# A change to a kernel

A Trainium2 kernel in raw Bass. Each change is traced through the code before it is run; then its result is given, and at the end why.

## The inputs

From the reference program:

~~~python
D_MODEL = 1024
BATCH = 1
SEQ = 256
DEPTH = 2
DEC_BATCH = 8
DEC_SEQ = 8
PAST_LEN = 2048
PAGE_SIZE = 128
MIX_WIDTH = D_MODEL
GLA_HEADS = 4
GLA_WIDTH = MIX_WIDTH // 2
GLA_DV = GLA_WIDTH // GLA_HEADS
GLA_DK = GLA_DV // 2
GLA_KW = GLA_HEADS * GLA_DK
GLA_RANK = 16
GLA_GATE_NORM = 16.0
GDN_HEADS = 4
GDN_WIDTH = MIX_WIDTH - GLA_WIDTH
GDN_DK = GDN_WIDTH // GDN_HEADS
GDN_DV = GDN_DK
CONV_W = 4
CHUNK = 64
PEER_HEADS = 8
PEER_QDIM = 256
PEER_HALF = PEER_QDIM // 2
N_KEYS = 128
N_EXPERTS = N_KEYS * N_KEYS
PEER_TOPK = 16
PEER_BLOCK = 256
PLE_DIM = 256
EPS = 1e-6
SPLIT_SIZES = (GLA_KW, GLA_KW, GLA_WIDTH, GLA_WIDTH, GLA_RANK, 3 * GDN_WIDTH, GDN_WIDTH, GDN_HEADS, GDN_HEADS)
IN_WIDTH = sum(SPLIT_SIZES)
kernel_name = 'hybrid_gla_gdn_peer_step'
~~~

The reference program's inputs, by name, type and shape:

~~~text
x_prompt: float32 [1, 256, 1024]
x_sample: float32 [8, 8, 1024]
state_gla: float32 [2, 8, 4, 64, 128]
state_gdn: float32 [2, 8, 4, 128, 128]
state_conv: float32 [2, 8, 3, 1536]
p_prompt: float32 [2, 1, 256, 256]
p_sample: float32 [2, 8, 8, 256]
norm_mix: float32 [2, 1024]
w_in: float32 [2, 1024, 3608]
w_gla_up: float32 [2, 16, 256]
b_gla_gate: float32 [2, 256]
gla_norm: float32 [2, 128]
conv_w: float32 [2, 4, 1536]
gdn_a_log: float32 [2, 4]
gdn_dt_bias: float32 [2, 4]
gdn_norm: float32 [2, 128]
w_out: float32 [2, 1024, 1024]
norm_ffn: float32 [2, 1024]
w_peer_q: float32 [2, 1024, 2048]
peer_sub_keys: float32 [2, 8, 2, 128, 128]
peer_u: float32 [2, 16384, 1024]
peer_v: float32 [2, 16384, 1024]
norm_ple: float32 [2, 1024]
w_ple_gate: float32 [2, 1024, 1024]
b_ple_gate: float32 [2, 1024]
w_ple_proj: float32 [2, 256, 1024]
norm_final: float32 [1024]
~~~

## The kernel

This version passes the check below. Parts that the changes do not touch are left out, as marked.

~~~python
from contextlib import ExitStack
import concourse.bass as bass
from concourse import mybir
F32 = mybir.dt.float32
U32 = mybir.dt.uint32
ALU = mybir.AluOpType
ACT = mybir.ActivationFunctionType
AX = mybir.AxisListType.X
P = 128
EPS = 1e-6
GATE_NORM = 16.0
LOWEST = -3.0e38
TILES = 3
# ... lines 14 to 16 left out
TOPK = 16
G = 8
WCOLS = 256
RING = 5
BANK = 512
def hybrid_trunk(nc, x_prompt, x_sample, state_gla, state_gdn, state_conv, p_prompt, p_sample,
# ... lines 23 to 26 left out
    DEPTH, NB, HG, DK, DV = state_gla.shape
    HD = state_gdn.shape[2]
    SEQ, D = x_prompt.shape[1:]
# ... lines 30 to 32 left out
    KD = D // P
    NEXP = peer_u.shape[1]
    HP, NK = peer_sub_keys.shape[1], peer_sub_keys.shape[3]
# ... lines 36 to 49 left out
    STEPS = [HP, HP, HP // 2]
    NSTEP = sum(STEPS)
# ... lines 52 to 60 left out
    with ctx:
# ... lines 62 to 64 left out
        xn = sb("xn", [P, TILES, D])
        aT = sb("aT", [P, KD, TILES * P])
        wring = sb("wring", [P, RING, KD, WCOLS])
        par_rows = sb("par_rows", [P, P])
        par = sb("par", [P, 76])
        PAR_MIX, PAR_FFN, PAR_PLE, PAR_CONV, PAR_GLA, PAR_GDN, PAR_BG = 0, 8, 16, 24, 72, 73, 74
        gain_row = sb("gain_row", [P, D])
        bias_row = gain_row[0:1, :]
# ... lines 73 to 75 left out
        ones = sb("ones", [P, P])
# ... lines 77 to 88 left out
        ssq = sb("ssq", [P, 4])
        rstd = sb("rstd", [P, 4])
# ... lines 91 to 120 left out
        def view(off, *dims, rows=P):
            n = 1
            for d in dims:
                n *= d
            assert off + n <= ARENA, (off, dims)
            v = arena[0:rows, off:off + n]
            if len(dims) == 2:
                v = v.rearrange("p (a b) -> p a b", b=dims[1])
            elif len(dims) == 3:
                v = v.rearrange("p (a b c) -> p a b c", b=dims[1], c=dims[2])
            return v
# ... lines 132 to 185 left out
        SUM_BANK = [(6, 7, 6), (7, 7, 6)]
        OUT_UNITS = [(0, m) for m in range(4)] + [(i, m) for m in range(4) for i in (1, 2)]
        LAST_UNIT = [3, 10, 11]
        MIX_BANK = (3, 7, 6)
# ... lines 190 to 195 stand in the diff
        keys_n = view(0, 2 * HP, P)
        qT = view(26112, 2, TILES * P)
        scores = view(16384, NSTEP, 2, NK)
        keysT = view(21504, 2 * HP, NK)
        diag = view(23552, G, P)
        onehot = view(24576, 2, TOPK, TOPK)
        cand = view(25088, TOPK, TOPK)
        cand2 = view(25344, TOPK * TOPK)
# ... lines 204 to 209 stand in the diff
        HEADS = [1, 2, 3, 4, 5, 6, 7, 0]
        POS = {hd: n for n, hd in enumerate(HEADS)}
        pe_beside, act_beside, dve_beside = {}, {}, {}
        for n_, hd_ in enumerate(HEADS[2:]):
            a_ = 4 * n_
# ... lines 215 to 220 left out
        for i_ in range(2):
            b_ = PER_TILE * (i_ + 1)
            dve_beside[b_] = [("add", i_)]
            act_beside[b_ + 1] = [("square", i_)]
            dve_beside[b_ + 2] = [("mean", i_)]
            act_beside[b_ + 2] = [("root", i_)]
            dve_beside[b_ + 3] = [("scale", i_)]
            pe_beside[b_ + 3, 1] = [("turn", i_)]
            act_beside[b_ + 5] = [("turn", i_)]
            for m_, at_ in enumerate((6, 7, 10, 11)):
                pe_beside[b_ + at_, 0] = [("embed", i_, m_, 0)]
# ... lines 232 to 237 stand in the diff
            return ps[:, 4 + m if i == 2 else 6 + m % 2, 0:WCOLS]
        def emb_of(i, m):
            if i == 2:
                return ps[:, 2 + m // 2, WCOLS * (m % 2):WCOLS * (m % 2 + 1)]
            return ps[:, 6 + m % 2, WCOLS:2 * WCOLS]
        def score_of(i):
            return ps[:, 2 + i // 2, 256 * (i % 2):256 * (i % 2) + 2 * NK]
        def bank(n, rows=P, cols=BANK):
            return ps[0:rows, n, 0:cols]
        def heads(n, rows=P, cols=P):
            return ps[0:rows, n, 0:NH * P].rearrange("p (a b) -> p a b", b=P)[:, :, 0:cols]
        def sem(name):
            return ctx.enter_context(nc.semaphore(name))
# ... lines 251 to 256 stand in the diff
            layer_sems.append(sem(name))
            return layer_sems[-1]
# ... lines 259 to 264 left out
        rows_loaded = lsem("rows_loaded")
# ... lines 266 to 270 left out
        par_ready = lsem("par_ready")
        pT_ready = lsem("pT_ready")
        hist_ready = lsem("hist_ready")
        sq_done = lsem("sq_done")
        var_ready = lsem("var_ready")
        std_ready = lsem("std_ready")
# ... lines 277 to 282 stand in the diff
        soft_ready = lsem("soft_ready")
        g_ready = lsem("g_ready")
# ... lines 285 to 308 left out
        tail_ready = lsem("tail_ready")
        conv_rows_ready = lsem("conv_rows_ready")
# ... lines 311 to 317 stand in the diff
        v2_T = lsem("v2_T")
        v2tok_ready = lsem("v2tok_ready")
# ... lines 320 to 367 left out
        idx_ready = lsem("idx_ready")
        x_ready = lsem("x_ready")
        u_loaded = [lsem(f"u_loaded{r}") for r in range(G)]
        v_loaded = [lsem(f"v_loaded{r}") for r in range(G)]
        u_free = lsem("u_free")
# ... lines 373 to 377 left out
        ple_mm = lsem("ple_mm")
        ple_sig = lsem("ple_sig")
        ple_done = lsem("ple_done")
        act_step = lsem("act_step")
        dve_step = lsem("dve_step")
# ... lines 383 to 388 left out
            def after(self, ins):
                self.n += 1
                ins.then_inc(self.own, 1)
            def settle(self):
                self.eng.wait_ge(self.own, self.n)
# ... lines 394 to 407 left out
        def _(sp):
            sp.dma_start(h[:, 0:2, :], xp).then_inc(x_loaded, 16)
            sp.dma_start(h[0:64, 2, :], xs).then_inc(x_loaded, 16)
            sp.dma_start(h[64:P, 2, :], xs).then_inc(x_loaded, 16)
            with sp.Fori(0, DEPTH) as layer:
# ... lines 413 to 423 left out
                sp.dma_start(ptok[:, 0:2, :], pp).then_inc(ptok_loaded, 16)
                sp.dma_start(ptok[0:64, 2, :], pz).then_inc(ptok_loaded, 16)
                sp.dma_start(ptok[64:P, 2, :], pz).then_inc(ptok_loaded, 16)
# ... lines 427 to 433 left out
                sp.dma_start(w_up[:, :], of(w_gla_up, layer)).then_inc(small_loaded, 16)
# ... lines 435 to 440 left out
                def load_block(n):
                    t, c = blocks[n]
                    if n >= B_PQ + RING:
                        sp.wait_ge(q_mm, 1 + 2 * (n - RING - B_PQ))
                    elif n >= RING:
                        sp.wait_ge(block_used, n - RING + 1)
                    sp.dma_start(wring[:, n % RING, :, :],
                                 t[bass.ds(layer, 1), :, c:c + WCOLS].rearrange(
# ... lines 449 to 451 left out
                sp.dma_start(gain_row[:, :], row(norm_ffn, layer).to_broadcast([P, D])
                             ).then_inc(rows_loaded, 16)
# ... lines 454 to 478 stand in the diff
            for t, value in ((ident, 0.0), (twin, 0.0), (ones, 1.0), (zero, 0.0), (incl64, 1.0),
                             (incl128, 1.0), (low128, 1.0), (sub16, 1.0), (incl8, 1.0), (low8, 1.0),
                             (same8, 1.0), (seqmask, 1.0), (half_of, 1.0), (reset, 1.0), (ba, 0.0), (gst, 0.0),
                             (eps, EPS), (table_base, 0.0), (hid, 0.0)):
# ... lines 483 to 513 left out
            with pool.Fori(0, DEPTH) as layer:
                pool.wait_ge(xT_done, 1)
# ... lines 516 to 587 left out
                for q4 in range(NQUAD):
                    step = q4 // 4
                    if q4 % 4 == 0:
                        pool.wait_ge(idx_ready, step + 1)
                    for n in range(Q4 * q4, Q4 * q4 + Q4):
                        at = idx_u[:, step % 3, n % TOPK:n % TOPK + 1]
                        pool.wait_ge(u_free, n + 1)
                        pool.indirect_dma_start(
                            urow[:, n % G, :], None, u_l,
                            bass.IndirectOffsetOnAxis(ap=at, axis=0)).then_inc(u_loaded[n % G], 16)
                    for n in range(Q4 * q4, Q4 * q4 + Q4):
                        at = idx_u[:, step % 3, n % TOPK:n % TOPK + 1]
                        pool.wait_ge(v_free, n + 1)
                        pool.indirect_dma_start(
                            vrow[:, n % G, :], None, v_l,
                            bass.IndirectOffsetOnAxis(ap=at, axis=0)).then_inc(v_loaded[n % G], 16)
                pool.wait_ge(u_free, G + NSTEP * TOPK)
                pool.wait_ge(v_free, G + NSTEP * TOPK)
# ... lines 606 to 621 left out
            return (0, 1, 2) if k < INNER else (0, 1)
        def evacuations(upto, who):
# ... lines 624 to 640 stand in the diff
                R = ROWS[i]
                act.wait_ge(go_mm if which == 0 else do_mm, n + 1)
                if which == 0:
                    act.wait_ge(att_ready, 3)
                act.activation(squares(which, i).rearrange("p (a b) -> p a b", b=R),
                               heads(3 + i, P, R), ACT.Square).then_inc(on_sq, 1)
            def out_log(which, n):
                i = ORDER[which][n]
                act.wait_ge(on_sum, TILES * which + n + 1)
                act.activation(squares(which, i), bank(SUM_BANK[which][n], cols=NH * ROWS[i]), ACT.Ln,
                               bias=eps[:, 0:1], scale=1.0 / P).then_inc(on_ln, 1)
            def out_inverse(which, n):
                act.wait_ge(on_ln, TILES * which + n + 1)
                v = squares(which, ORDER[which][n])
                act.activation(v, v, ACT.Exp, scale=-0.5).then_inc(on_inv, 1)
            def out_norm(which):
                for n in range(TILES):
                    out_square(which, n)
                for n in range(TILES):
                    out_log(which, n)
# ... lines 661 to 669 stand in the diff
                act.activation(pT[:, 1, :], ps[:, 6, 0:TILES * P], ACT.Copy).then_inc(pT_ready, 1)
                def conv_silu(f):
                    act.wait_ge(conv_done, f + 1)
                    act.activation(qkvc[:, f, :], qkvc[:, f, :], ACT.Silu).then_inc(qkv_act, 1)
                for n, (name, f, blk) in enumerate(units):
# ... lines 675 to 703 left out
                    if n == 5:
# ... lines 705 to 718 left out
                        act.activation(q_mid[:, :, :], q_mid[:, :, :], ACT.Ln,
                                       bias=ones[:, 0:1]).then_inc(gx_ready, 1)
                        act.activation(beta[:, :, :], ba[:, :, 0:HD], ACT.Sigmoid
                                       ).then_inc(soft_ready, 1)
                    if n == 14:
                        act.wait_ge(gst_ready, 1)
                        act.activation(eb[:, :, :], gst[:, :, :], ACT.Exp)
                        act.activation(kds[:, :, :], kds[:, :, :], ACT.Exp).then_inc(gst_exp, 1)
# ... lines 727 to 744 left out
                for m in range(5):
                    c = slice(512 * m, 512 * (m + 1))
                    act.activation(l2sq[:, c], qkvc[:, 0:2 * NH, :].rearrange("p a b -> p (a b)")[:, c],
                                   ACT.Square).then_inc(l2_sq, 1)
                for m in range(5):
                    act.wait_ge(l2_sum, m + 1)
                    act.activation(l2sq[:, 512 * m:512 * (m + 1)], bank(m % 3), ACT.Ln,
                                   bias=eps[:, 0:1]).then_inc(l2_ln, 1)
# ... lines 753 to 759 stand in the diff
                    act.activation(v2tok[0:ROWS[i], i, :], bank(i, ROWS[i]), ACT.Copy
                                   ).then_inc(v2tok_ready, 1)
                for i in range(TILES):
                    act.wait_ge(k2_T, i + 1)
                    act.activation(k2tok[0:ROWS[i], i, :], bank(i, ROWS[i]), ACT.Copy
# ... lines 765 to 769 left out
                for i in range(TILES):
                    R = ROWS[i]
                    act.wait_ge(dargs, i + 1)
                    act.activation(temp(i, 0, R)[:, :, 0:R], temp(i, 0, R)[:, :, 0:R], ACT.Exp,
                                   scale=-1.0)
# ... lines 775 to 787 left out
                for k, (to, _, _, who) in enumerate(solve):
                    for i in solve_tiles(k):
                        n += 1
                        if who == "act":
                            R = ROWS[i]
                            act.wait_ge(solve_mm, n)
                            act.activation(slot(to[i], R)[:, :, 0:R], heads(i + 3 * (k % 2), R, R),
                                           ACT.Copy).then_inc(solve_act, 1)
                for i in range(2):
                    act.wait_ge(y_mm, i + 1)
                    act.activation(temp(i, 0), heads(1), ACT.Copy).then_inc(y_out, 1)
                    if i == 0:
# ... lines 800 to 802 left out
                        act.activation(vnew(2, 64), heads(7, 64), ACT.Copy).then_inc(vs_ready, 1)
# ... lines 804 to 806 left out
                    act.activation(vnew(i), heads(2), ACT.Copy).then_inc(vn_ready, 1)
# ... lines 808 to 816 left out
                def softmax(step):
# ... lines 818 to 820 left out
                    act.activation(gexp[:, :], cv[:, :], ACT.Exp, bias=ncv[:, 0:1],
                                   accum_out=esum[:, 0:1]).then_inc(gate_exp, 1)
                def first_scores():
                    act.wait_ge(q_mm, 1)
                    act.activation(qT[:, :, 0:P], bank(4, cols=2 * P).rearrange(
                        "p (c t) -> p c t", c=2), ACT.Copy).then_inc(q_out, 1)
                    act.wait_ge(score_mm, 1)
                    act.activation(scores[:, 0:1, :, :].rearrange("p a b c -> p (a b c)"),
                                   ps[:, 4, 2 * P:2 * P + 2 * NK], ACT.Copy).then_inc(score_out, 1)
                def tile_root(i):
# ... lines 831 to 837 stand in the diff
                    act.wait_ge(xT_done, KD + i + 1)
                    for b in range(2):
                        ins = act.activation(aT[:, 4 * b:4 * b + 4, P * i:P * (i + 1)],
                                             heads(XT_BANK[i][b]), ACT.Copy)
                    ins.then_inc(aT_ready, 1)
                def gather_operand(i):
                    if i > 0:
                        act.wait_ge(u_free, G + TOPK * HP * i)
                    else:
                        act.wait_ge(score_out, 1)
                    act.activation(x_bank, xn[:, i, :], ACT.Copy).then_inc(x_ready, 1)
# ... lines 849 to 863 left out
                def score(hd):
# ... lines 865 to 870 left out
                    act.activation(scores[rows, s0:s0 + 1, :, :].rearrange(flat),
                                   score_of(2)[rows, :], ACT.Copy).then_inc(score_out, 1)
# ... lines 873 to 876 left out
                def square(i):
                    act.wait_ge(h_added, i + 1)
# ... lines 879 to 896 stand in the diff
                    if n >= 2:
                        act.wait_ge(ple_done, n - 1)
                    act.activation(sig[:, n % 2, :], gate_of(i, m), ACT.Sigmoid
                                   ).then_inc(ple_sig, 1)
                for q4 in range(NQUAD):
                    step, first = q4 // 4, Q4 * q4
                    unit = ident if step < 2 * HP else twin
                    c = slice(first % TOPK, first % TOPK + Q4)
                    act.wait_ge(u_free, G + first + Q4)
# ... lines 906 to 910 left out
                    for n in range(first, first + Q4):
                        act.wait_ge(v_free, n + 1)
                        act.activation(diag[:, n % G, :], unit[:, :], ACT.Copy,
                                       scale=wgt[:, step % 3, n % TOPK:n % TOPK + 1]
# ... lines 915 to 917 left out
                    for what, *of_ in act_beside.get(q4, ()):
                        if what == "query":
                            query(*of_)
                        elif what == "score":
                            score(*of_)
                        elif what == "square":
                            square(*of_)
                        elif what == "root":
# ... lines 926 to 961 stand in the diff
                return t[0:R, 0:R].unsqueeze(1).to_broadcast([R, NH, R])
            def per_head(t, R, n=P):
                return t.unsqueeze(2).to_broadcast([R, NH, n])
            def out_norm(which, own):
                gain = par[:, PAR_GLA + which:PAR_GLA + which + 1]
# ... lines 967 to 980 left out
            def pick_first(step, picks):
                s_ = scores[:, step, :, :]
                dve.wait_ge(score_out, 1 if step == 0 else POS[step] + 2 if step < HP else HP + 1)
# ... lines 984 to 1031 left out
            def pick_fourth_rest(step, picks):
# ... lines 1033 to 1044 left out
                if step >= 3:
                    dve.wait_ge(v_free, G + TOPK * (step - 2))
                dve.tensor_scalar(idx_u[:, step % 3, :], idx_f[:, :], table_base[:, 0:1], None,
                                  ALU.add).then_inc(idx_ready, 1)
# ... lines 1049 to 1069 left out
            def dots(q4):
                step = q4 // 4
                if q4 % PER_TILE == 0:
                    dve.wait_ge(x_ready, q4 // PER_TILE + 1)
                for n in range(Q4 * q4, Q4 * q4 + Q4):
                    k = n % TOPK
                    dve.wait_ge(u_loaded[n % G], (n // G + 1) * 16)
                    dve.tensor_tensor_reduce(
                        out=urow[:, n % G, :], in0=urow[:, n % G, :], in1=x_bank, scale=1.0,
                        scalar=0.0, op0=ALU.mult, op1=ALU.add,
                        accum_out=hid[:, step % 3, k:k + 1]).then_inc(u_free, 1)
# ... lines 1081 to 1085 left out
            def add_sum(i):
                dve.wait_ge(v_free, G + TOPK * sum(STEPS[:i + 1]))
                dve.tensor_tensor(h[:, i, :], h[:, i, :],
# ... lines 1089 to 1103 stand in the diff
                dve.wait_ge(ple_sig, n + 1)
# ... lines 1105 to 1115 stand in the diff
                for f in range(NC3):
                    ins = dve.tensor_copy(hv[:, f, :, 0:CONV_W - 1], ps[:, 4, 24 * f:24 * (f + 1)]
# ... lines 1118 to 1121 left out
                own.after(dve.tensor_tensor(ypos[:, :, :], ba[:, :, HD:2 * HD],
                                            ad[:, 1, :].unsqueeze(1).to_broadcast([P, TILES, HD]),
# ... lines 1124 to 1154 left out
                scale = float(DK) ** -0.5
# ... lines 1156 to 1206 left out
                for c in range(SEQ // GLA_CHUNK):
                    dve.wait_ge(gU_mm, c + 1)
                    at = GLA_CHUNK * (c + 1) - 1
                    for r in range(2):
                        for s_ in range(2):
# ... lines 1212 to 1215 left out
                            else:
                                ins = dve.scalar_tensor_tensor(
                                    gS[rows, r, :], gS[rows, r, :], e_all[rows, r, at:at + 1], u,
# ... lines 1219 to 1228 stand in the diff
                dve.sem_inc(qk_ready, 1)
                dve.wait_ge(gs_decayed, 1)
                gs4 = gSs[:, :, :].rearrange("p (b r) v -> p b r v", r=2)
                for n in range(8):
# ... lines 1233 to 1236 left out
                    dve.tensor_tensor(s_, s_, ps[rows, n % 3, :].rearrange("p (b v) -> p b v", b=4),
                                      ALU.add).then_inc(gs_add, 1)
# ... lines 1239 to 1303 left out
                for k, (to, _, _, who) in enumerate(solve):
                    for i in solve_tiles(k):
# ... lines 1306 to 1315 left out
                        if who == "+":
                            dve.tensor_tensor(t, src, t, ALU.add).then_inc(solve_dve, 1)
# ... lines 1318 to 1335 left out
                for n in range(12):
                    for j in (n,) if n < 5 else (5, 6, 7) if n == 5 else ():
# ... lines 1338 to 1340 left out
                        dve.tensor_tensor(s_, s_, bank(j % 3).rearrange("p (b v) -> p b v", b=4),
                                          ALU.add).then_inc(ds_add, 1)
# ... lines 1343 to 1347 left out
                    if n == LAST_UNIT[i]:
                        tile_rstd(i, i + 1, own)
                        if i == 0:
                            dve.wait_ge(rows_loaded, 16)
                        dve.scalar_tensor_tensor(xn[:, i, :], h[:, i, :], rstd[:, i:i + 1],
                                                 gain_row[:, :], ALU.mult, ALU.mult
                                                 ).then_inc(xn_ready, 1)
# ... lines 1355 to 1358 left out
                    if n == 6:
                        dve.sem_inc(u_free, G)
# ... lines 1361 to 1366 left out
                for q4 in range(NQUAD):
# ... lines 1368 to 1372 left out
                    if step < NSTEP:
                        pick_part(step, part, True, picks)
                    for what, i, *of_ in dve_beside.get(q4, ()):
                        if what == "add":
                            add_sum(i)
                        elif what == "mean":
# ... lines 1379 to 1417 stand in the diff
                                       xn[:, i, P * k:P * (k + 1)], ident[:, :])
                ins.then_inc(xT_done, 1)
            def arrived(n):
                pe.wait_ge(w_loaded[n % RING], 16 * (n // RING + 1))
            def product(out, n, c, cols, moving):
                for k in range(KD):
                    ins = mm(out, wring[:, n % RING, k, c:c + cols], moving(k), k == 0, k == KD - 1)
                return ins
            def out_sum(which, n):
                i = ORDER[which][n]
                pe.wait_ge(on_sq, TILES * which + n + 1)
                before = SUM_BANK[which][:n]
                if SUM_BANK[which][n] in before:
                    pe.wait_ge(on_ln, TILES * which + before.index(SUM_BANK[which][n]) + 1)
# ... lines 1432 to 1437 stand in the diff
                transpose_rows()
                pe.wait_ge(ptok_loaded, 48)
# ... lines 1440 to 1522 left out
                def l2_sums(pieces):
                    for m in pieces:
                        pe.wait_ge(l2_sq, m + 1)
                        if m >= 3:
                            pe.wait_ge(l2_ln, m - 2)
# ... lines 1528 to 1561 left out
                pe.wait_ge(l2_ln, 5)
# ... lines 1563 to 1714 left out
                for n in range(12):
# ... lines 1716 to 1746 left out
                        ins.then_inc(key_T, 1)
                    if n == 6:
# ... lines 1749 to 1758 stand in the diff
                        ins.then_inc(q_mm, 1)
                        pe.wait_ge(q_out, 1)
                        for c in range(2):
                            ins = mm(ps[:, 4, P * (2 + c):P * (3 + c)], qT[:, c, 0:P],
                                     keysT[:, c, :])
                        ins.then_inc(score_mm, 1)
# ... lines 1765 to 1773 stand in the diff
                        arrived(blk)
                    if part == 0 and POS[hd] > 0:
                        pe.wait_ge(q_out, 1 + 2 * (POS[hd] - 1) + c + 1)
                    for k in range(4 * part, 4 * part + 4):
                        ins = mm(ps[:, 6 + c, t0:NT], wring[:, blk % RING, k, P * c:P * (c + 1)],
                                 aT[:, k, t0:NT], k == 0, k == KD - 1)
                    if part == 1:
                        ins.then_inc(q_mm, 1)
                def score(hd):
                    pe.wait_ge(q_out, 1 + 2 * POS[hd] + 2)
                    pe.wait_ge(score_out, POS[hd] + 1)
                    for i in range(1 if hd == 0 else 0, TILES):
                        for c in range(2):
                            ins = mm(score_of(i)[:, P * c:P * (c + 1)],
                                     qT[:, c, P * i:P * (i + 1)], keysT[:, 2 * hd + c, :])
                    ins.then_inc(score_mm, 1)
                for hd in HEADS[:2]:
                    for c in range(2):
                        query(hd, c, 0)
# ... lines 1793 to 1824 stand in the diff
                           w_proj[:, k, WCOLS * m:WCOLS * (m + 1)], k == 0, k == KP - 1)
                def add_rows(first):
                    tile = first // (TOPK * HP)
                    for n in (first, first + 1):
                        pe.wait_ge(v_loaded[n % G], (n // G + 1) * 16)
                        pe.wait_ge(diag_ready, n + 1)
                        for m in range(2):
                            ins = mm(bank(ACC_BANK[tile] + m), diag[:, n % G, :],
# ... lines 1833 to 1835 left out
                for q4 in range(NQUAD):
                    if q4 == PER_TILE:
                        pe.wait_ge(score_out, HP + 1)
                    elif q4 == 2 * PER_TILE:
                        pe.wait_ge(h_added, 1)
                    for part in range(2):
                        add_rows(Q4 * q4 + 2 * part)
                        for what, *of_ in pe_beside.get((q4, part), ()):
                            if what == "query":
                                query(*of_)
                            elif what == "score":
                                score(*of_)
                            elif what == "turn":
                                turn(*of_)
                            else:
                                embed(*of_)
                    if q4 == NQUAD - 3:
# ... lines 1853 to 1858 stand in the diff
                    embed(2, m, 1)
                meet(pe, layer)
_INS = ["x_prompt", "x_sample", "state_gla", "state_gdn", "state_conv", "p_prompt", "p_sample",
        "norm_mix", "w_in", "w_gla_up", "b_gla_gate", "gla_norm", "conv_w", "gdn_a_log",
        "gdn_dt_bias", "gdn_norm", "w_out", "norm_ffn", "w_peer_q", "peer_sub_keys", "peer_u",
        "peer_v", "norm_ple", "w_ple_gate", "b_ple_gate", "w_ple_proj", "norm_final"]
# ... lines 1865 to 1892 left out
~~~

## The check

Each version is built for the chip and then run in the instruction-level simulator with its race detector on. The run must end, and the outputs must be finite and agree with the reference within bounds. A version can fail by a data race, a semaphore race, a deadlock, NaN or inf, wrong values, a read of memory that it has not written, or a refusal by the build. The simulator fills memory that was never written with NaN and refuses most reads of bytes that still belong to an earlier tile. The race detector takes semaphore waits and drains, with what follows from them, as order. Queue order serves between TensorE's matmuls and transposes, except in the row-tile case below; on another engine it does not order a compute instruction's write after an earlier compute instruction's read, whatever the distance. It also counts as data races, when nothing orders them, two engines on one PSUM bank and 32-partition quadrant, reads included; two matmuls from different row tiles of one tiling mode into one bank and quadrant; and two Pool instructions in which different Q7 cores both read or both write the same 16 partitions, the cores being counted from each operand's start partition. A wait on an engine's compute instruction covers its earlier compute instructions. Most reads of SBUF or PSUM bytes last written under another tensor's name are refused, padding included.

## Change 1, to the kernel above

~~~diff
--- before.py
+++ after.py
@@ -190,6 +190,7 @@
         KEY_BANK = (4, 0, 1, 2)
         XT_BANK = [(2, 4), (0, 1), (2, 3)]
         ACC_BANK = (0, 2, 0)
+        TURN_BANK = (6, 6, 0)
         oall = aT
         urow = view(0, G, D)
         vrow = view(G * D, G, D)
@@ -204,6 +205,7 @@
         s_cut = view(25856, 2, NK)
         w_proj = view(26880, KP, D)
         sig = view(26112, 2, WCOLS)
+        fin_row = view(16384, D)
         Q4 = 4
         NQUAD = NSTEP * TOPK // Q4
         PER_TILE = HP * TOPK // Q4
@@ -232,6 +234,11 @@
                 pe_beside[b_ + at_, 1] = [("embed", i_, m_, 1)]
                 act_beside[b_ + at_ + 2] = [("embed", i_, m_)]
                 dve_beside[b_ + at_ + 3] = [("embed", i_, m_)]
+        n_ = PER_TILE + 16
+        act_beside[n_] = [("next_square", 0)]
+        dve_beside[n_ + 1] = [("next_mean", 0)]
+        act_beside[n_ + 1] = [("next_root", 0)]
+        dve_beside[n_ + 2] = [("next_scale", 0)]
         ps = ctx.enter_context(nc.psum_tensor("ps", [P, 8, BANK], F32))
         x_bank = ps[:, 4:6, :].rearrange("p a b -> p (a b)")
         def gate_of(i, m):
@@ -251,6 +258,7 @@
         x_loaded, const_ready, layer_done, cleared = map(
             sem, ("x_loaded", "const_ready", "layer_done", "cleared"))
         y_stored = sem("y_stored")
+        start_norm = sem("start_norm")
         pool_made, met = map(sem, ("pool_made", "met"))
         layer_sems = []
         def lsem(name):
@@ -277,6 +285,7 @@
         xn_ready = lsem("xn_ready")
         xT_done = lsem("xT_done")
         aT_ready = lsem("aT_ready")
+        aT_half = lsem("aT_half")
         unit_mm = lsem("unit_mm")
         unit_out = lsem("unit_out")
         y_in = lsem("y_in")
@@ -311,7 +320,6 @@
         l2_sq = lsem("l2_sq")
         l2_sum = lsem("l2_sum")
         l2_ln = lsem("l2_ln")
-        l2_inv = lsem("l2_inv")
         qk_ready = lsem("qk_ready")
         k2_T = lsem("k2_T")
         k2tok_ready = lsem("k2tok_ready")
@@ -454,25 +462,29 @@
                 for n in range(RING, B_PQ + 2 * RING):
                     load_block(n)
                 sp.wait_ge(mix_add, 12)
-                sp.wait_ge(xn_ready, 2 * TILES)
+                sp.wait_ge(xn_ready, TILES)
                 sp.dma_start(bias_row, row(b_ple_gate, layer)).then_inc(rows_loaded, 16)
                 sp.dma_start(w_proj[:, :, :], w_ple_proj[bass.ds(layer, 1), :, :].rearrange(
                     "o (k p) n -> p (o k) n", p=P)).then_inc(wproj_loaded, 16)
                 for n in range(B_PQ + 2 * RING, len(blocks)):
                     load_block(n)
+                sp.wait_ge(idx_ready, HP)
+                sp.wait_ge(ple_mm, 1)
+                sp.dma_start(fin_row, norm_final.rearrange("(o d) -> o d", o=1).to_broadcast([P, D])
+                             ).then_inc(rows_loaded, 16)
                 sp.drain().then_inc(layer_done, 1)
                 sp.wait_ge(layer_done, (layer + 1) * 5)
                 sp.sem_inc(met, 1)
                 sp.sem_clear(range(first, last + 1))
                 sp.drain().then_inc(cleared, 1)
-            sp.dma_start(gain_row[:, :], norm_final.rearrange("(o d) -> o d", o=1).to_broadcast([P, D])
-                         ).then_inc(rows_loaded, 16)
+            yp = y_prompt.rearrange("o (i p) d -> p (o i) d", p=P)
+            for i in range(2):
+                sp.wait_ge(xn_ready, i + 1)
+                sp.dma_start(yp[:, i, :], xn[:, i, :]).then_inc(y_stored, 16)
             sp.wait_ge(xn_ready, 3)
-            sp.dma_start(y_prompt.rearrange("o (i p) d -> p (o i) d", p=P), xn[:, 0:2, :]
-                         ).then_inc(y_stored, 16)
             sp.dma_start(y_sample.rearrange("b t d -> (b t) d"), xn[0:64, 2, :]
                          ).then_inc(y_stored, 16)
-            sp.wait_ge(y_stored, 32)
+            sp.wait_ge(y_stored, 48)
         @block.gpsimd
         def _(pool):
             made = Steps(pool, pool_made)
@@ -624,17 +636,12 @@
             return sum(len(solve_tiles(k)) for k in range(upto) if (solve[k][3] == "act") == (who == "act"))
         @block.scalar
         def _(act):
-            def norm(own):
-                for i in range(TILES):
-                    act.activation(xn[:, i, :], h[:, i, :], ACT.Square,
-                                   accum_out=ssq[:, i:i + 1]).then_inc(sq_done, 1)
-                act.wait_ge(var_ready, 1)
-                act.activation(rstd[:, 0:3], ssq[:, 0:3], ACT.Sqrt).then_inc(std_ready, 1)
+            def gained():
                 act.wait_ge(par_ready, 1)
-                for k in range(KD):
+                for k in range(0, KD, 2):
                     act.wait_ge(xT_done, k + 1)
                     g0 = PAR_MIX + k
-                    act.activation(aT[:, k, :], ps[:, k % 2, 0:TILES * P], ACT.Copy,
+                    act.activation(aT[:, k, :], ps[:, k % 4, 0:TILES * P], ACT.Copy,
                                    scale=par[:, g0:g0 + 1]).then_inc(aT_ready, 1)
             def out_square(which, n):
                 i = ORDER[which][n]
@@ -661,9 +668,14 @@
                 for n in range(TILES):
                     out_inverse(which, n)
             act.wait_ge(x_loaded, 48)
+            for i in range(TILES):
+                act.activation(xn[:, i, :], h[:, i, :], ACT.Square,
+                               accum_out=ssq[:, i:i + 1]).then_inc(start_norm, 1)
+            act.wait_ge(start_norm, 4)
+            act.activation(rstd[:, 0:3], ssq[:, 0:3], ACT.Sqrt).then_inc(start_norm, 1)
             with act.Fori(0, DEPTH) as layer:
                 own = Steps(act, act_step)
-                norm(own)
+                gained()
                 act.wait_ge(const_ready, 1)
                 act.wait_ge(first_T, 2)
                 act.activation(pT[:, 0, :], ps[:, 5, 0:TILES * P], ACT.Copy)
@@ -753,7 +765,7 @@
                 act.wait_ge(l2_ln, 5)
                 for s_ in range(2):
                     v = l2sq[:, NH * NT * s_:NH * NT * (s_ + 1)]
-                    act.activation(v, v, ACT.Exp, scale=-0.5).then_inc(l2_inv, 1)
+                    act.activation(v, v, ACT.Exp, scale=-0.5).then_inc(l2_ln, 1)
                 out_norm(0)
                 for i in range(TILES):
                     act.wait_ge(v2_T, i + 1)
@@ -831,7 +843,7 @@
                     act.wait_ge(mix_add, LAST_UNIT[i] + 1)
                     act.activation(xn[:, i, :], h[:, i, :], ACT.Square,
                                    accum_out=ssq[:, i:i + 1]).then_inc(sq_done, 1)
-                    act.wait_ge(var_ready, i + 2)
+                    act.wait_ge(var_ready, i + 1)
                     act.activation(rstd[:, i:i + 1], ssq[:, i:i + 1], ACT.Sqrt
                                    ).then_inc(std_ready, 1)
                 def tile_T(i):
@@ -879,18 +891,25 @@
                     act.activation(xn[:, i, :], h[:, i, :], ACT.Square,
                                    accum_out=ssq[:, i:i + 1]).then_inc(sq_done, 1)
                 def root(i):
-                    act.wait_ge(var_ready, 4 + i + 1)
+                    act.wait_ge(var_ready, TILES + 2 * i + 1)
                     act.activation(rstd[:, i:i + 1], ssq[:, i:i + 1], ACT.Sqrt
                                    ).then_inc(std_ready, 1)
                 def turn(i):
                     act.wait_ge(xT_done, KD + 3 + i + 1)
-                    for k in range(KD):
+                    for k in range(0, KD, 2 if i == 2 else 1):
                         g0 = PAR_PLE + k
                         ins = act.activation(
-                            aT[:, k, P * i:P * (i + 1)],
-                            ps[:, 6 + k // 4, P * (k % 4):P * (k % 4 + 1)], ACT.Copy,
-                            scale=par[:, g0:g0 + 1])
+                            aT[:, k, P * i:P * (i + 1)], heads(TURN_BANK[i] + k // 4)[:, k % 4, :],
+                            ACT.Copy, scale=par[:, g0:g0 + 1])
                     ins.then_inc(aT_ready, 1)
+                def next_square(i):
+                    act.wait_ge(ple_done, 4 * (i + 1))
+                    act.activation(xn[:, i, :], h[:, i, :], ACT.Square,
+                                   accum_out=ssq[:, i:i + 1]).then_inc(sq_done, 1)
+                def next_root(i):
+                    act.wait_ge(var_ready, TILES + 2 * i + 2)
+                    act.activation(rstd[:, i:i + 1], ssq[:, i:i + 1], ACT.Sqrt
+                                   ).then_inc(std_ready, 1)
                 def embed(i, m):
                     n = 4 * i + m
                     act.wait_ge(ple_mm, n + 1)
@@ -926,36 +945,36 @@
                             root(*of_)
                         elif what == "turn":
                             turn(*of_)
+                        elif what == "next_square":
+                            next_square(*of_)
+                        elif what == "next_root":
+                            next_root(*of_)
                         else:
                             embed(*of_)
+                next_square(1)
+                next_root(1)
                 square(2)
                 root(2)
                 turn(2)
                 for m in range(4):
                     embed(2, m)
+                next_square(2)
+                next_root(2)
                 meet(act, layer)
-            for i in range(TILES):
-                act.activation(xn[:, i, :], h[:, i, :], ACT.Square,
-                               accum_out=ssq[:, i:i + 1]).then_inc(sq_done, 1)
-            act.wait_ge(var_ready, 1)
-            act.activation(rstd[:, 0:3], ssq[:, 0:3], ACT.Sqrt).then_inc(std_ready, 1)
         @block.vector
         def _(dve):
-            def norm(own):
-                dve.wait_ge(sq_done, TILES)
-                dve.tensor_scalar(ssq[:, 0:3], ssq[:, 0:3], 1.0 / D, EPS, ALU.mult, ALU.add
-                                  ).then_inc(var_ready, 1)
-                dve.wait_ge(std_ready, 1)
-                own.after(dve.reciprocal(rstd[:, 0:3], rstd[:, 0:3]))
-                own.settle()
-                for i in range(TILES):
-                    dve.tensor_scalar(xn[:, i, :], h[:, i, :], rstd[:, i:i + 1], None, ALU.mult
-                                      ).then_inc(xn_ready, 1)
+            def gained():
+                dve.wait_ge(par_ready, 1)
+                for k in range(1, KD, 2):
+                    dve.wait_ge(xT_done, k + 1)
+                    g0 = PAR_MIX + k
+                    dve.tensor_scalar(aT[:, k, :], ps[:, k % 4, 0:TILES * P], par[:, g0:g0 + 1],
+                                      None, ALU.mult).then_inc(aT_half, 1)
             def tile_rstd(i, before, own):
-                dve.wait_ge(sq_done, before + 3)
+                dve.wait_ge(sq_done, before)
                 dve.tensor_scalar(ssq[:, i:i + 1], ssq[:, i:i + 1], 1.0 / D, EPS, ALU.mult,
                                   ALU.add).then_inc(var_ready, 1)
-                dve.wait_ge(std_ready, before + 1)
+                dve.wait_ge(std_ready, before)
                 own.after(dve.reciprocal(rstd[:, i:i + 1], rstd[:, i:i + 1]))
                 own.settle()
             def over_heads(t, R):
@@ -1089,15 +1108,32 @@
                                   ps[:, ACC_BANK[i]:ACC_BANK[i] + 2, :].rearrange("p a b -> p (a b)"),
                                   ALU.add).then_inc(h_added, 1)
             def mean(i):
-                dve.wait_ge(sq_done, TILES + i + 4)
+                dve.wait_ge(sq_done, TILES + 2 * i + 1)
                 dve.tensor_scalar(ssq[:, i:i + 1], ssq[:, i:i + 1], 1.0 / D, EPS, ALU.mult,
                                   ALU.add).then_inc(var_ready, 1)
             def rescale(i, own):
-                dve.wait_ge(std_ready, TILES + i + 2)
+                dve.wait_ge(std_ready, TILES + 2 * i + 1)
                 own.after(dve.reciprocal(rstd[:, i:i + 1], rstd[:, i:i + 1]))
                 own.settle()
                 dve.tensor_scalar(xn[:, i, :], h[:, i, :], rstd[:, i:i + 1], None, ALU.mult
                                   ).then_inc(xn_ready, 1)
+            def next_mean(i):
+                dve.wait_ge(sq_done, TILES + 2 * i + 2)
+                dve.tensor_scalar(ssq[:, i:i + 1], ssq[:, i:i + 1], 1.0 / D, EPS, ALU.mult,
+                                  ALU.add).then_inc(var_ready, 1)
+            def next_scale(i, own):
+                dve.wait_ge(std_ready, TILES + 2 * i + 2)
+                own.after(dve.reciprocal(rstd[:, i:i + 1], rstd[:, i:i + 1]))
+                own.settle()
+                dve.tensor_scalar(xn[:, i, :], h[:, i, :], rstd[:, i:i + 1], None, ALU.mult)
+            def turn_half():
+                dve.wait_ge(xT_done, KD + 2 * TILES)
+                for k in range(1, KD, 2):
+                    g0 = PAR_PLE + k
+                    ins = dve.tensor_scalar(
+                        aT[:, k, P * 2:P * 3], heads(TURN_BANK[2] + k // 4)[:, k % 4, :],
+                        par[:, g0:g0 + 1], None, ALU.mult)
+                ins.then_inc(aT_half, 1)
             def embed(i, m, own):
                 n = 4 * i + m
                 t, g_ = h[:, i, WCOLS * m:WCOLS * (m + 1)], sig[:, n % 2, :]
@@ -1105,11 +1141,20 @@
                 own.after(dve.tensor_tensor(g_, g_, emb_of(i, m), ALU.mult))
                 own.settle()
                 dve.tensor_tensor(t, t, g_, ALU.add).then_inc(ple_done, 1)
+            dve.wait_ge(start_norm, 3)
+            dve.tensor_scalar(ssq[:, 0:3], ssq[:, 0:3], 1.0 / D, EPS, ALU.mult, ALU.add
+                              ).then_inc(start_norm, 1)
+            dve.wait_ge(start_norm, 5)
+            dve.reciprocal(rstd[:, 0:3], rstd[:, 0:3]).then_inc(start_norm, 1)
+            dve.wait_ge(start_norm, 6)
+            for i in range(TILES):
+                dve.tensor_scalar(xn[:, i, :], h[:, i, :], rstd[:, i:i + 1], None, ALU.mult
+                                  ).then_inc(start_norm, 1)
             with dve.Fori(0, DEPTH) as layer:
                 own, picks = Steps(dve, dve_step), Steps(dve, pick_step)
                 dve.wait_ge(first_T, 1)
                 dve.tensor_copy(par[:, :], ps[:, 7, 0:76]).then_inc(par_ready, 1)
-                norm(own)
+                gained()
                 dve.wait_ge(const_ready, 1)
                 dve.wait_ge(first_T, 3)
                 hv = halo[:, :, :].rearrange("p f (b t) -> p f b t", b=NB)
@@ -1219,10 +1264,10 @@
                                     ALU.mult, ALU.add)
                     ins.then_inc(gS_ready, 1)
                 inv = l2sq[:, :].rearrange("p (a b) -> p a b", b=NT)
-                dve.wait_ge(l2_inv, 1)
+                dve.wait_ge(l2_ln, 6)
                 dve.scalar_tensor_tensor(qkvc[:, 0:NH, :], qkvc[:, 0:NH, :], float(P) ** -0.5,
                                          inv[:, 0:NH, :], ALU.mult, ALU.mult)
-                dve.wait_ge(l2_inv, 2)
+                dve.wait_ge(l2_ln, 7)
                 own.after(dve.tensor_tensor(qkvc[:, NH:2 * NH, :], qkvc[:, NH:2 * NH, :],
                                             inv[:, NH:2 * NH, :], ALU.mult))
                 own.settle()
@@ -1379,39 +1424,41 @@
                             mean(i)
                         elif what == "scale":
                             rescale(i, own)
+                        elif what == "next_mean":
+                            next_mean(i)
+                        elif what == "next_scale":
+                            next_scale(i, own)
                         else:
                             embed(i, *of_, own)
+                next_mean(1)
+                next_scale(1, own)
                 add_sum(2)
                 mean(2)
                 rescale(2, own)
+                turn_half()
                 for m in range(4):
                     embed(2, m, own)
+                next_mean(2)
+                next_scale(2, own)
+                dve.wait_ge(rows_loaded, 48)
                 dve.tensor_scalar(table_base[:, :], table_base[:, :], float(NEXP), None, ALU.add)
                 meet(dve, layer)
-            dve.wait_ge(sq_done, 3)
-            dve.tensor_scalar(ssq[:, 0:3], ssq[:, 0:3], 1.0 / D, EPS, ALU.mult, ALU.add
-                              ).then_inc(var_ready, 1)
-            dve.wait_ge(std_ready, 1)
-            dve.wait_ge(rows_loaded, 16)
-            dve.reciprocal(rstd[:, 0:3], rstd[:, 0:3]).then_inc(dve_step, 1)
-            dve.wait_ge(dve_step, 1)
             for i in range(TILES):
-                dve.scalar_tensor_tensor(xn[:, i, :], h[:, i, :], rstd[:, i:i + 1], gain_row[:, :],
-                                         ALU.mult, ALU.mult).then_inc(xn_ready, 1)
+                dve.tensor_tensor(xn[:, i, :], xn[:, i, :], fin_row, ALU.mult).then_inc(xn_ready, 1)
         @block.tensor
         def _(pe):
             def mm(out, lhsT, rhs, start=True, stop=True):
                 return pe.matmul(out, lhsT, rhs, start=start, stop=stop, skip_group_check=True)
             def transpose_rows():
-                pe.wait_ge(xn_ready, TILES)
                 for k in range(KD):
-                    if k >= 2:
-                        pe.wait_ge(aT_ready, k - 1)
+                    if k >= 4:
+                        pe.wait_ge(aT_half if k % 2 else aT_ready, k // 2 - 1)
                     for i in range(TILES):
-                        ins = pe.transpose(ps[:, k % 2, P * i:P * (i + 1)],
+                        ins = pe.transpose(ps[:, k % 4, P * i:P * (i + 1)],
                                            xn[:, i, P * k:P * (k + 1)], ident[:, :])
                     ins.then_inc(xT_done, 1)
-                pe.wait_ge(aT_ready, KD)
+                pe.wait_ge(aT_ready, KD // 2)
+                pe.wait_ge(aT_half, KD // 2)
             def transpose_tile(i, banks):
                 for k in range(KD):
                     ins = pe.transpose(heads(banks[k // 4])[:, k % 4, :],
@@ -1432,6 +1479,7 @@
                 mm(bank(SUM_BANK[which][n], cols=NH * ROWS[i]), ones[:, :], squares(which, i)
                    ).then_inc(on_sum, 1)
             pe.wait_ge(const_ready, 1)
+            pe.wait_ge(start_norm, 9)
             with pe.Fori(0, DEPTH) as layer:
                 pe.wait_ge(par_loaded, 7 * 16)
                 pe.transpose(ps[:, 7, 0:76], par_rows[0:76, :], ident[0:76, 0:76]).then_inc(first_T, 1)
@@ -1749,10 +1797,10 @@
                         pe.sem_inc(v_free, G)
                         pe.wait_ge(ds_add, 8)
                         pe.wait_ge(key_out, 1)
-                        pe.wait_ge(xn_ready, TILES + 1)
+                        pe.wait_ge(xn_ready, 1)
                         transpose_tile(0, XT_BANK[0])
                         arrived(B_PQ)
-                        pe.wait_ge(aT_ready, KD + 1)
+                        pe.wait_ge(aT_ready, KD // 2 + 1)
                         for c in range(2):
                             ins = product(ps[:, 4, P * c:P * (c + 1)], B_PQ, P * c, P,
                                           lambda k: aT[:, k, 0:P])
@@ -1765,9 +1813,9 @@
                 pe.wait_ge(score_out, 1)
                 pe.wait_ge(key_out, 4)
                 for i in (1, 2):
-                    pe.wait_ge(xn_ready, TILES + i + 1)
+                    pe.wait_ge(xn_ready, i + 1)
                     transpose_tile(i, XT_BANK[i])
-                pe.wait_ge(aT_ready, KD + 3)
+                pe.wait_ge(aT_ready, KD // 2 + 3)
                 def query(hd, c, part):
                     blk, t0 = B_PQ + 1 + POS[hd], P if hd == 0 else 0
                     if part == 0 and c == 0:
@@ -1793,32 +1841,36 @@
                         query(hd, c, 1)
                     score(hd)
                 def turn(i):
-                    pe.wait_ge(xn_ready, 2 * TILES + i + 1)
+                    pe.wait_ge(xn_ready, TILES + i + 1)
                     if i > 0:
                         pe.wait_ge(ple_done, 4 * i)
                     else:
                         pe.wait_ge(q_out, 1 + 2 * HP)
-                    transpose_tile(i, (6, 7))
+                    transpose_tile(i, (TURN_BANK[i], TURN_BANK[i] + 1))
                 def embed(i, m, part):
                     n, blk = 4 * i + m, B_PLE + m
                     if part == 0:
                         if i == 0:
                             arrived(blk)
                         if m == 0:
-                            pe.wait_ge(aT_ready, KD + 3 + i + 1)
+                            pe.wait_ge(aT_ready, KD // 2 + 3 + i + 1)
+                        if n == 0:
                             pe.wait_ge(wproj_loaded, 16)
                             pe.wait_ge(rows_loaded, 32)
                         if i < 2:
                             if n >= 2:
                                 pe.wait_ge(ple_done, n - 1)
                             project(i, m)
-                        mm(gate_of(i, m), ones[0:1, :], bias_row[:, WCOLS * m:WCOLS * (m + 1)],
-                           True, False)
+                            offset(i, m)
+                        elif m == 0:
+                            pe.wait_ge(aT_half, KD // 2 + 1)
                     for k in range(2) if part == 0 else range(2, KD):
                         ins = mm(gate_of(i, m), aT[:, k, P * i:P * (i + 1)],
                                  wring[:, blk % RING, k, :], False, k == KD - 1)
                     if part == 1:
                         ins.then_inc(ple_mm, 1)
+                def offset(i, m):
+                    mm(gate_of(i, m), ones[0:1, :], bias_row[:, WCOLS * m:WCOLS * (m + 1)], True, False)
                 def project(i, m):
                     for k in range(KP):
                         mm(emb_of(i, m), pT[:, k, P * i:P * (i + 1)],
@@ -1853,6 +1905,10 @@
                         pe.wait_ge(h_added, 2)
                         for m in range(4):
                             project(2, m)
+                pe.wait_ge(u_free, G + NSTEP * TOPK)
+                pe.wait_ge(ple_done, 8)
+                for m in range(4):
+                    offset(2, m)
                 turn(2)
                 for m in range(4):
                     embed(2, m, 0)
~~~

### Trace

1. Hunks in order.
- `TURN_BANK = (6, 6, 0)`: tile 2 turns through banks 0 and 1.
- `fin_row`: arena 16384..17407, over `scores`.
- New beside entries at `PER_TILE + 16`.
- New semaphores `start_norm` and `aT_half`; `l2_inv` removed.
- SP: `xn_ready` wait 6→3, `fin_row` load in the loop, three stores, `y_stored` 48.
- ACT: `norm` becomes `gained` (even k, banks k%4); the first norm moves before the loop.
- ACT: the Exp pair increments `l2_ln`.
- ACT: `var_ready` waits renumbered; `turn(2)` takes even k only; `next_square`, `next_root` added; final norm removed.
- DVE: `gained` (odd k), renumbered waits, `next_mean`, `next_scale`, `turn_half`, start norm, `l2_ln` 6 and 7, final product with `fin_row`.
- PE: `transpose_rows` on four banks, `start_norm` 9, renumbered waits, `offset` split out and issued early for tile 2.

2. Constants. KD = 8, HP = 8, STEPS = [8, 8, 4], NSTEP = 20, NQUAD = 80, PER_TILE = 32, n_ = 48.

3. `start_norm`: can different increments meet one wait? ACT's three Squares give 1..3. DVE waits 3 and gives 4. ACT waits 4, Sqrt gives 5. DVE waits 5, the reciprocal gives 6. DVE waits 6, and three scales give 7..9. PE waits 9. Every increment sits behind the wait on the previous value, so each value has one source. The DVE write of `xn` follows ACT's Square write through value 3, and `h` is covered by `x_loaded` 48 on ACT.

4. `gained` and `transpose_rows`: bank conflict? ACT reads k = 0, 2, 4, 6 from banks 0, 2, 0, 2. DVE reads k = 1, 3, 5, 7 from banks 1, 3, 1, 3. The two engines never share a bank. PE reuse by `pe.wait_ge(aT_half if k % 2 else aT_ready, k // 2 - 1)`:
- k=4: `aT_ready` 1, ACT's k=0, bank 0.
- k=5: `aT_half` 1, DVE's k=1, bank 1.
- k=6: `aT_ready` 2, bank 2.
- k=7: `aT_half` 2, bank 3.
The closing waits are 4 and 4. DVE's pointer scalar `par` is covered by `dve.wait_ge(par_ready, 1)`. One PSUM tensor input with an SBUF output is legal on DVE.

5. The removed `pe.wait_ge(xn_ready, TILES)`. Layer 0 is covered by `start_norm` 9. For layer 1, `next_scale` carries no increment, so the order rests on `meet`, whose lines are left out. The same holds for the final `tensor_tensor` on `xn`.

6. Renumbered counts within a layer.
- `sq_done`, `var_ready`, `std_ready`: `tile_root` gives 1..3, then square(0) at quad 33 gives 4, next(0) at 48 gives 5, square(1) at 65 gives 6, next(1) 7, square(2) 8, next(2) 9. The formulas `TILES + 2*i + 1` = 4, 6, 8 and `TILES + 2*i + 2` = 5, 7, 9 agree.
- `xn_ready`: 1..3 from the FFN norm, 4..6 from `rescale`; PE waits 1, 2, 3, then `TILES + i + 1` = 4, 5, 6.
- `aT_ready`: 4 from `gained`, `tile_T` gives 5..7, `turn` gives 8..10; PE waits 5, 7, then 8, 9, 10.
- `aT_half`: 4, then 5 from `turn_half`, waited as `KD // 2 + 1`.
All the counts match.

7. Beside keys: is an entry overwritten? For tile 0, ACT uses 33, 34, 37, 40, 41, 44, 45 and DVE uses 32, 34, 35, 41, 42, 45, 46. The new keys are ACT 48, 49 and DVE 49, 50, and tile 1 starts at 64. The printed keys are all distinct.

8. `l2_ln`: `act.wait_ge(l2_ln, 5)` precedes the two new increments, so 6 and 7 come only from the Exp instructions. PE's waits on 1, 2 and 5 are still first met by the Ln increments.

9. `next_square(i)` overwrites `xn[:, i]` and `ssq`. It waits `ple_done` 4(i+1). That follows `ple_sig`, `ple_mm` and hence PE's transposes of `xn[:, i]`, and it follows DVE's `rescale(i)`. `next_scale` reads `h` after `std_ready`, which descends from the same `ple_done`. Tile 1 needs `ple_done` 8, given at DVE quad 78, before either engine leaves the loop, so no cycle forms.

10. `fin_row` covers `scores` steps 0..3 (256 floats each). The load waits `idx_ready` 8, after the picks of steps 0..7, which themselves wait on `score_out`. On `rows_loaded`, PE waits 32 before `ple_mm` 1, and SP issues the third load only after `sp.wait_ge(ple_mm, 1)`, so 32 cannot be filled by the third DMA. `dve.wait_ge(rows_loaded, 48)` precedes the clear and the final read. `urow` and `vrow` end at 16384, just below it.

11. Early `offset(2, m)` writes banks 4..7, columns 0:256, with start. `u_free` 328 covers DVE's last read of `x_bank` (banks 4, 5). `ple_done` 8 covers the ACT and DVE reads of banks 6 and 7. The transposes that follow go to banks 0 and 1, so they clear no written-bits of the open groups. PE's write to banks 0 and 1 waits `xn_ready` 6, which DVE gives after `add_sum(2)` has read them.

12. `turn(2)` and `turn_half`: two readers in one bank? PE's `transpose_tile(2, (0, 1))` puts k = 0..3 in bank 0 and k = 4..7 in bank 1, on all 128 partitions, and raises `xT_done` once, to 14.
- ACT: `act.wait_ge(xT_done, KD + 3 + i + 1)` = 14, then reads `heads(TURN_BANK[i] + k // 4)[:, k % 4, :]` for k = 0, 2 (bank 0) and 4, 6 (bank 1).
- DVE: `dve.wait_ge(xT_done, KD + 2 * TILES)` = 14, then reads k = 1, 3 (bank 0) and 5, 7 (bank 1).
Does anything order them? DVE's latest knowledge of ACT is `std_ready` 8 from `root(2)`, which precedes `turn(2)`. ACT's latest knowledge of DVE comes through PE's `xn_ready` 6, from `rescale(2)`, which precedes `turn_half`. Neither waits on `aT_ready` or `aT_half`; only PE does, afterwards. The split here is by column slot inside a bank, whereas in step 4 it was by bank. The Trainium skill, page "PSUM — Partial Sum Buffer", states that ScalarE and VectorE reads on one bank and quadrant collide even at disjoint columns, and the check counts such a pair as a data race. Banks 0 and 1 are each read by both engines on all four quadrants with no order between them.

13. After the loop, `xn_ready` 1..3 gates the three stores and `y_stored` reaches 3 × 16 = 48. One layer semaphore replaces another and one global semaphore is added; the full total cannot be formed from the printed lines.

14. Weighing. The counts, hang checks and `fin_row` lifetime close. The reliance on `meet` (step 5) stays open but arises only at the end of layer 0. The conflict of step 12 comes earlier, in the tail of layer 0, and holds on every schedule because both engines are released by the same `xT_done` value. The forecast is a PSUM bank conflict between ACT's `turn(2)` and DVE's `turn_half`, reported as a data race.

Verdict before the run: it fails with a data race (chance of passing: 4 in 100).

### Result

The version failed with a data race.

~~~text
PsumBankConflict: PSUM bank conflict (core 0): Activation READ(ps) and the earlier DVE READ(ps) both use PSUM bank 0, partitions 0-31, and nothing orders them: the earlier instruction is DVE instruction #1609 and engine Activation is only synchronized with DVE instructions through #1607.
Prior Instruction I-6815 : DVE TensorScalarPtr out=[dt.float32@aT_set+1408:[[3072, 128], [1, 128]]] in=[dt.float32@ps_set+384:[[4096, 128], [1, 128]], dt.float32@par_set+19:[[76, 128], [1, 1]]] op0=AluOpType.mult reverse0=False op1=AluOpType.bypass reverse1=False apply_transpose=False is_tensor_scalar_addr=False is_scalar_tensor_tensor=False is_tensor_tensor_scan=False negate_second_output=False 
Current Instruction I-4486 : ACT Activation wait:S[xT_done]>=14 out=[dt.float32@aT_set+256:[[3072, 128], [1, 128]]] in=[dt.float32@ps_set:[[4096, 128], [1, 128]], 0, dt.float32@par_set+16:[[76, 128], [1, 1]], 0] func=ActivationFunctionType.Copy 
~~~

## Trying a fix

Step 12 found this fault. The DVE read at `ps_set+384` with `par_set+19` is `turn_half` k=3. ACT's at `ps_set` with `par_set+16` is `turn(2)` k=0; both are in bank 0. The repair tried here splits by bank: ACT takes k=0..3, DVE takes k=4..7.

~~~diff
--- before.py
+++ after.py
@@ -897,5 +897,5 @@
                 def turn(i):
                     act.wait_ge(xT_done, KD + 3 + i + 1)
-                    for k in range(0, KD, 2 if i == 2 else 1):
+                    for k in range(KD // 2 if i == 2 else KD):
                         g0 = PAR_PLE + k
                         ins = act.activation(
@@ -1129,5 +1129,5 @@
             def turn_half():
                 dve.wait_ge(xT_done, KD + 2 * TILES)
-                for k in range(1, KD, 2):
+                for k in range(KD // 2, KD):
                     g0 = PAR_PLE + k
                     ins = dve.tensor_scalar(
~~~

With k // 4 as bank index, ACT reads only bank 0 and DVE only bank 1, so the two need no order. All eight columns of `aT` for tile 2 are still written once, each loop still gives one increment, and PE waits on both before `embed(2, 0, 0)`. No count or space changes. The remaining risk is a later fault that this one hid, chiefly the reliance on `meet` for `xn` at the layer's end. Chance of passing: 87 in 100.

The patched version passed the check.

The pass confirms the split by bank: the reported conflict is gone and no other fault shows in the check (the patched version was not run on a chip). The patch cures the fault and adds no wait. The split by bank is one repair, not the only one: an order between the two engines' reads, or one engine reading both banks, would also meet the rule. ACT and DVE still share the turn of tile 2, four k each, and may overlap in different banks. Nothing of the change is given up, and `gained` needs no mending, since its k % 4 already keeps the banks apart.

## Why change 1 failed

The rule comes from the check and from the Trainium skill, "PSUM — Partial Sum Buffer": two engines that access one bank and quadrant with no order between them can collide, reads against reads included, even at disjoint columns. In the earlier kernel ACT alone read the turn's transposes out of PSUM, so no second reader needed an order.

By that page a run of the failing version on the chip would go wrong where the reads overlap: status 1004 and mostly wrong data read (not run).

The trace in hindsight. Step 12 decided it; the message reports one pair of the conflict that it forecast.

Step 5 rested on the left-out lines of `meet`; steps 8, 10 and 13 also leaned on unprinted lines (the calls of `l2_sums`, the picks' reads of `scores`, the semaphore total). The patched version keeps all of those lines, so the simulator accepts that ordering for layer 1, the final product and the `fin_row` load. That settles the check only, not the chip. Step 14 is wrong that the reliance on `meet` "arises only at the end of layer 0": by step 5 it arises again after layer 1, before the final `tensor_tensor`. In step 3, "every increment" is too wide: the three Squares follow one another without a wait, as do the three scales, and only each group sits behind a wait; that each value has one source still holds.

To carry over. When a PSUM evacuation is split between ScalarE and VectorE behind one semaphore value, map each index to its bank and confirm that the split falls between banks or quadrants, not between column slots of one bank, or else order the two engines' reads with a wait.
